# A change to a kernel

A Trainium2 kernel in raw Bass. Each change is traced through the code before it is run; then its result is given, and at the end why.

## The inputs

From the reference program:

~~~python
D_MODEL = 1024
BATCH = 1
SEQ = 256
DEPTH = 1
CHUNK = 64
POOL_GROUPS = 4
POOL_WINDOWS = (2, 4, 8, 16)
POOL_WIDTH = D_MODEL // 2
POOL_GROUP_DIM = POOL_WIDTH // POOL_GROUPS
SB_HEAD_DIM = 64
SB_HEADS = D_MODEL // 128
SB_WIDTH = SB_HEADS * SB_HEAD_DIM
SB_BLOCK = 128
MEM_LEN = 256
X_HEADS = 4
X_HEAD_DIM = D_MODEL // 16
X_WIDTH = X_HEADS * X_HEAD_DIM
N_BRANCHES = 3
D_FF = -(-8 * D_MODEL // (3 * 256)) * 256
RMS_EPS = 1e-6
IN_WIDTH = POOL_WIDTH + 3 * SB_WIDTH + X_WIDTH + N_BRANCHES * D_MODEL
HEAD_DIM = 64
MOBA_HEADS = 8
MOBA_BLOCK = 256
MOBA_TOPK = 3
DSA_HEADS = 8
DSA_MAX_TOPK = 256
IDX_HEADS = 8
IDX_DIM = 64
N_GROUPS = 4
EXPERTS_PER_GROUP = 8
N_EXPERTS = N_GROUPS * EXPERTS_PER_GROUP
EXPERT_TOPK = 2
EXPERT_FF = 512
DISPATCH_BLOCK = 256
Q_CHUNK = 128
ROPE_THETA = 10000.0
NEG = -1e30
MOBA_WIDTH = MOBA_HEADS * HEAD_DIM
DSA_WIDTH = DSA_HEADS * HEAD_DIM
IDX_SCALE = (IDX_HEADS * IDX_DIM) ** -0.5
IN_COLS = sum(IN_SIZES)
def setup_inputs(seed=0):
    out = dict(first_inputs(seed))
    for name, value in second_inputs(seed + 1).items():
        if name != "x":
            out[name + "_2"] = value
    return out
def setup_inputs(seed=0):
    import zlib
    import numpy as np
    out = dict(_drawn_inputs(seed))
    spreads = {}
    factors = {'pool_scale': 2.792,
     'norm_mem': 6.942,
     'norm_ffn_post': 3.063,
     'g_mix_2': 4.26,
     'g_ffn_2': 4.033,
     'b_group_2': 8.0,
     'b_expert_2': 16.01,
     'g_final_2': 8.093}
    for name, (base, spread) in spreads.items():
        noise = np.random.default_rng([zlib.crc32(name.encode()), seed]).standard_normal(out[name].shape)
        drawn = base * np.exp(spread * noise) if base else spread * noise
        out[name] = __import__('jax').numpy.asarray(drawn.astype(out[name].dtype))
    for name, factor in factors.items():
        out[name] = (out[name] * factor).astype(out[name].dtype)
    return out
~~~

## The kernel

This version passes the check below. Parts that the changes do not touch are left out, as marked.

~~~python
import numpy as np
import concourse.bass as bass
from concourse import mybir
F32 = mybir.dt.float32
F32R = mybir.dt.float32r
I32 = mybir.dt.int32
ACT = mybir.ActivationFunctionType
ALU = mybir.AluOpType
AX = mybir.AxisListType
P = 128
T = 256
TB = T // P
D = 1024
KC = D // P
DH = 64
# ... lines 16 to 19 left out
UC = 256
# ... lines 21 to 28 left out
SLOTS = 32
CHOICE_WARM = 10
QUAD = 4
# ... lines 32 to 80 left out
    def add(name, w, c0, kc=KC, cols=UC, k0=0, **more):
        src = w[k0 * P:(k0 + kc) * P, c0:c0 + cols].rearrange("(c p) n -> p c n", p=P)
# ... lines 83 to 106 left out
        src = down[i * UC:(i + 1) * UC, :].rearrange("(c p) n -> p c n", p=P)
# ... lines 108 to 115 left out
    src = w2.rearrange("(c p) n -> p c n", p=P)
# ... lines 117 to 139 left out
    first = {}
# ... lines 141 to 238 left out
def layers_kernel(nc, a, table, windows, out):
# ... lines 240 to 243 left out
    NF = FF // UC
# ... lines 245 to 251 left out
    SLOT_B = 4 * UNIT
    arena_at = at
    arena = put("arena", [P, 12, UNIT], F32)
    ring = arena[:, 1:4, :]
    split_at = at
    w_split = put("w_split", [P, 3, 2, UNIT], F32R)
    w_hi, w_lo = w_split[:, :, 0, :], w_split[:, :, 1, :]
# ... lines 259 to 261 left out
    x_hi, x_lo = x_both[:, :, 0, :], x_both[:, :, 1, :]
# ... lines 263 to 274 left out
    vec = put("vec", [P, 44], F32)
    ones_r = put("ones", [P, P], F32R)
    ones = ones_r[:, :].bitcast(F32)
    stat = put("stat", [P, 8, 8], F32)
# ... lines 279 to 290 left out
    ident = const("ident")
    temp_at = arena_at + 4 * SLOT_B
    temp_end = arena_at + 12 * SLOT_B
    where = temp_at
    def temp(name, shape, dt=F32, at_=None):
        nonlocal where
        if at_ is None:
            at_ = where
            where += 4 * int(np.prod(shape[1:]))
            assert where <= temp_end, name
        return nc.alloc_sbuf_tensor_at(name, shape, dt, offset=at_)
# ... lines 302 to 312 left out
    xq = temp("xq", [P, 2, T])
    mk = temp("mk", [P, 2, T])
    mv = temp("mv", [P, TB, T])
    gates_at = where
    gates = temp("gates", [P, 24, T])
    win = temp("win", [P, 4, CAUSAL], at_=arena_at)
    pool_w_sb = temp("pool_w_sb", [P, 4, P])
    mixed = temp("mixed", [P, 4, T], at_=gates_at + 16384 + 1024)
    x_f = temp("x_f", [P, KC, T], at_=gates_at)
# ... lines 322 to 327 stand in the diff
    silu_g = temp("silu_g", [P, 2 * T], at_=heads_end)
    act_f = temp("act_f", [P, 2 * T], at_=heads_end + 2048)
    low_g, low_u = (temp(f"low_{n}", [P, 2 * T], at_=heads_end + 4096 + 2048 * i) for i, n in enumerate("gu"))
    where = heads_end
    kb, qb = (temp(n, [P, 4, T]) for n in ("kb", "qb"))
    vb = temp("vb", [P, TB, 512])
    ki = temp("ki", [P, T])
    score = temp("score", [P, CAUSAL])
# ... lines 336 to 385 left out
    ps = nc.alloc_psum_tensor("ps", [P, 8, 512], F32)
    bank_of, banks_of, bank_before = {}, {}, {}
# ... lines 388 to 401 left out
        bank_of[u], banks_of[u], bank_before[u] = banks[0], banks, [last_in.get(bank) for bank in banks]
        for i, bank in enumerate(banks):
# ... lines 404 to 414 left out
    even_w, odd_w = ([even_w3[:, :, :] if s is None else slots(s, b) for s, b in zip(at3, (KC, KC, 4))]
                     for at3 in SLOT_OF)
    fourth_w = [extra_w1[:, :, :], extra_w3[:, :, :], even_w[2]]
    third_w = [t[:, :, :].rearrange("p s (c n) -> p (s c) n", c=b // 2) for t, b in zip(third, (KC, KC, 4))]
    def sem(name):
        return nc.alloc_semaphore(name)
    landed = [sem(f"unit_landed{i}") for i in range(3)]
    hi_ready, lo_ready = sem("w_hi_ready"), sem("w_lo_ready")
# ... lines 423 to 428 stand in the diff
    in_mem, in_rows, in_ident, in_table, in_win, in_mix = (
        sem(f"in_{n}") for n in ("mem", "rows", "ident", "table", "windows", "mix"))
    in_x = [sem("in_x0"), sem("in_x1")]
# ... lines 432 to 437 left out
    row_done, f_ready, xh_ready, x_ready = sem("rstd_row_done"), sem("x_f_ready"), sem("x_hi_ready"), sem("x_ready")
# ... lines 439 to 448 left out
    sq_done, mean_done, root_done, norm_T = (sem(n) for n in ("sq_done", "mean_done", "rstd_done", "norm_T"))
    pool_w, pool_mixed, pool_p, pool_out = (sem(n) for n in ("pool_w", "pool_mixed", "pool_p", "pool_out"))
    z_done, prep_done, exp_done, mid_ready, mid_done, expo_ready, soft_full, soft_high, right_ready, o_done, pair_out = (
        sem(n) for n in ("z_done", "prep_done", "exp_done", "mid_ready", "mid_done", "expo_ready", "soft_full", "soft_high",
                         "right_ready", "o_done", "pair_out"))
# ... lines 454 to 486 left out
    def wait_out(eng, u, half=1):
# ... lines 488 to 507 left out
    first = {}
# ... lines 509 to 516 left out
            eng.wait_ge(piece_done, m + 1 - sum(v < u for v in piece_at))
        else:
            eng.wait_ge(unit_done, u + 1)
    N_ROPE = len(rope_of)
# ... lines 521 to 526 stand in the diff
    def chunks_of(x, j):
        return x[:, 4 * (j // 2):4 * (j // 2) + 4, P * (j % 2):P * (j % 2) + P]
    def in_chunks(bank):
        return ps[:, bank, :].rearrange("p (a b) -> p a b", a=4)
# ... lines 531 to 539 left out
    def _(sp):
        def load(u):
            if u >= 3:
                sp.wait_ge(lo_ready, u - 2)
            kc, cols = units[u]["kc"], units[u]["cols"]
            dst = ring[:, u % 3, 0:kc * cols].rearrange("p (c n) -> p c n", c=kc)
# ... lines 546 to 556 stand in the diff
            load(u)
        sp.dma_start(mem_tok[:, :, :], a["mem"][0].rearrange("(b p) n -> p b n", p=P)).then_inc(in_mem, 16)
        for u in range(4, S2 + 3):
            load(u)
        up_v = a["w_ffn_in"][0].rearrange("(c p) n -> p c n", p=P)
        down_v = a["w_ffn_out"][0].rearrange("(c p) n -> p c n", p=P)
        with sp.Fori(2, NF - 1) as i:
            addresses = [sp.snap(i * UC), sp.snap(i * UC + FF), sp.snap(i * 2 - 2)]
            freed = [sp.snap(i * 3 + (S2 - 3 + j - 2)) for j in range(3)]
            for j in range(3):
                s = (S2 + j) % 3
                sp.wait_ge(lo_ready, freed[j])
                if j < 2:
                    dst = ring[:, s, :].rearrange("p (c n) -> p c n", c=KC)
                    src = up_v[:, :, bass.ds(addresses[j], UC)]
                else:
                    dst = ring[:, s, :].rearrange("p (c n) -> p c n", c=2)
                    src = down_v[:, bass.ds(addresses[j], 2), :]
                sp.dma_start(dst, src).then_inc(landed[s], 16)
# ... lines 576 to 578 left out
        def expert_load(e, places, which, landing):
            src = sources[which][:, bass.ds(e, 1), :, :].rearrange("p e c n -> p (e c) n")
            sp.dma_start(places[which], src).then_inc(landing, 16)
        def half_load(which, half, e=0):
            n = (KC, KC, 4)[which] // 2
            part = slice(n * half, n * half + n)
            landing = (first_half, landed_w[0])[half][which]
            sp.dma_start(even_w[which][:, part, :], sources[which][:, e, part, :]).then_inc(landing, 16)
# ... lines 587 to 606 left out
        sp.wait_ge(lo_ready, U - 2)
# ... lines 608 to 610 left out
        sp.wait_ge(lo_ready, U)
# ... lines 612 to 621 left out
        for half in range(2):
# ... lines 623 to 655 left out
        for tb in range(TB):
# ... lines 657 to 660 left out
    def _(pool):
# ... lines 662 to 669 left out
        def inverse_root_by_block(n):
            event = post_event[n]
# ... lines 672 to 677 left out
        pool.wait_ge(landed[4 % 3], landings(4))
        pool.dma_start(win[:, :, :], windows).then_inc(in_win, 16)
        inverse_root(1)
        pool.wait_ge(landed[6 % 3], landings(6))
        pool.dma_start(prob_b[0][:, 0:2 * P], table[:, 0:2 * P]).then_inc(in_table, 16)
        pool.dma_start(tab[:, 0:rest - 2 * P], table[:, 2 * P:rest]).then_inc(in_table, 16)
        def add_branch(g, b, j, ended, m):
            total = g[:, 2 * j:2 * j + 2, :].rearrange("p a b -> p (a b)")
            part = g[:, 8 * b + 2 * j:8 * b + 2 * j + 2, :].rearrange("p a b -> p (a b)")
            pool.wait_ge(piece_out, m + 1)
            nc.gpsimd.tensor_tensor(total, total, part, ALU.add).then_inc(ended, 1)
# ... lines 689 to 715 left out
    def _(pe):
# ... lines 717 to 721 left out
        def unit(u):
            x = units[u]
            kc, cols, s = x["kc"], x["cols"], u % 3
# ... lines 725 to 728 left out
            pe.wait_ge(lo_ready, u + 1)
# ... lines 730 to 733 left out
            for before in bank_before[u]:
                if before is not None:
                    wait_out(pe, *before)
# ... lines 737 to 743 stand in the diff
            if u >= 2:
                pe.wait_ge(lo_ready, u + 1)
            for k in range(TB * 4):
                tb, c = (k % TB, k // TB) if u == 0 else (k // 4, k % 4)
                if j == 0 and c == 0 and bank_before[u][tb] is not None:
# ... lines 749 to 753 left out
                if u == out20 + 2 and c == 2:
                    turn_residual(tb)
                if u == out20 + 3 and (tb, c) == (0, 2):
# ... lines 757 to 765 stand in the diff
                             hi[:, c, :], lo[:, c, :], j == 0 and c == 0, j == 1 and c == 3)
                if j == 1 and k == 3:
                    last.then_inc(tok_half, 1)
            last.then_inc(unit_done, 1)
        def merge_unit(u, hi, lo):
            x, m0 = units[u], piece_at[u]
            kc, o = x["kc"], x["o0"]
            for i in range(len(x["js"])):
# ... lines 774 to 785 left out
                col = slice(2 * UC * (i // 2), 2 * UC * (i // 2) + 2 * UC)
# ... lines 787 to 800 left out
        def turn_sum(j, layer):
            pe.wait_ge((pool_sum, dve_sum)[j // 2], 2 * layer + j % 2 + 1)
            for i in range(4):
                last = nc.tensor.transpose(ps[:, 2 + j, P * i:P * i + P],
                                           half_of((gates, gates2)[layer], j)[:, P * i:P * i + P], ident)
            last.then_inc(sum_T, 1)
        def dense(x, bank, hi, lo, part_ready=None):
            kc, cols = x["kc"], x["cols"]
            a_hi, a_lo, o = x_hi, x_lo, 0
            if x["name"] in ("mk", "mv"):
                a_hi, a_lo, o = o_hi, o_lo, x.get("o0", 0)
            blocks = cols // P if x["form"] == "B" else TB
# ... lines 813 to 819 stand in the diff
                    n = 1 - n
                stop = k == kc * blocks - 1 or c == kc - 1 and not by_chunk
                if x["form"] == "A":
                    tok = slice(P * n, P * n + P)
                    last = three(ps[:, bank, cols * n:cols * n + cols], a_hi[:, o + c, tok], a_lo[:, o + c, tok],
                                 hi[:, c, :], lo[:, c, :], start, stop)
                elif x["name"] in ("g", "u"):
                    col = slice(P * n, P * n + P)
# ... lines 828 to 830 left out
                elif x["form"] == "B":
                    col = slice(P * n, P * n + P)
                    last = three(ps[:, bank, T * n:T * n + T], hi[:, c, col], lo[:, c, col],
                                 a_hi[:, o + c, :], a_lo[:, o + c, :], start, stop)
                else:
                    col = slice(P, P + 8) if n else slice(0, P)
# ... lines 837 to 839 left out
        def down(i, hi, lo):
            first, end = isinstance(i, int) and i == 0, isinstance(i, int) and i == NF - 1
            pe.wait_ge(act_ready, i + 1)
            o = 2 if end else 0
            for k in range(2 * TB):
                tb, half = divmod(k, 2)
                for c in range(2):
                    tok, col = slice(P * tb, P * tb + P), slice(512 * half, 512 * half + 512)
# ... lines 848 to 852 left out
        def triple(i):
            for j in range(3):
                x, s = units[S2 + j], (S2 + j) % 3
                pe.wait_ge(lo_ready, i * 3 + (S2 - 3 + j + 1))
# ... lines 857 to 864 left out
        after_norm = (first["p"], first["mk"], first["g"], first["kiwi"])
        def row(n):
            pe.wait_ge(root_done, mean_turn[norm_event[n]])
            for tb in range(TB):
                scale = stat[:, norm_event[n], 6 + tb:7 + tb].to_broadcast([P, P])
                last = mm(ps[:, (6, 6, 7, 2)[n], P * tb:P * tb + P], scale, ident, start=True, stop=True)
            last.then_inc(row_done, 1)
# ... lines 872 to 885 stand in the diff
                keep_warm(9, 0)
# ... lines 887 to 901 stand in the diff
                pe.wait_ge(in_rows, 80)
                pe.wait_ge(vec_ready, 1)
                nc.tensor.transpose(ps[:, 7, 0:44], rows[:, :], ident[0:44, 0:44]).then_inc(vec_T, 1)
                for g in range(4):
                    turn_over(mem_tok, g)
        def scores(k, lo):
# ... lines 908 to 910 left out
            bank = 4 + k % 2
# ... lines 912 to 922 left out
        def middle(k, lo):
# ... lines 924 to 926 left out
            m, src = ps[:, (6, 2)[k % 2], :], prob_b[k % 2]
# ... lines 928 to 961 left out
        def route_logits(r):
# ... lines 963 to 966 left out
            for c in range(4 * half, 4 * half + 4):
                last = mm(ps[:, 6 + tb, 0:36], n3T[:, r % 2, c % 4, :], w_route[:, c, :], start=c == 0,
                          stop=c == KC - 1)
            if r < 2:
                last.then_inc(logit_part, 1)
            if r == 3:
                last.then_inc(logit_done, 1)
        for step, *arg in plan:
# ... lines 975 to 990 stand in the diff
                row(arg[0])
                wait_out(pe, first["kiwi"])
                for tb in range(TB):
                    last = nc.tensor.transpose(ps[:, 3, 8 * tb:8 * tb + 8], score_b[0][0:8, P * tb:P * tb + P],
                                               ident[0:8, 0:8])
# ... lines 996 to 1006 left out
            elif step == "pool_window":
                wait_out(pe, first["p"] + 1)
                pe.wait_ge(in_win, 16)
                pe.wait_ge(f_ready, 1)
                for g in range(4):
                    dst = ps[:, 6, T * g:T * g + T] if g < 2 else ps[:, 7, T * (g - 2):T * (g - 2) + T]
                    col = slice(P * g, P * g + P)
# ... lines 1014 to 1016 left out
            elif step == "pool_mix":
                pe.wait_ge(in_table, 32)
                pe.wait_ge(pool_mixed, 1)
                pe.wait_ge(in_mix, 16)
# ... lines 1021 to 1024 left out
            elif step == "heads":
                s_, m_, v_ = arg
                lo = 0 if max(s_ + m_ + v_) < 12 else 12
                if 0 in s_:
                    wait_out(pe, first["xq"])
                    pe.wait_ge(pool_out, 1)
                if 8 in s_:
                    wait_out(pe, first["mv"])
                if 12 in s_:
                    pe.wait_ge(rope_done, N_ROPE)
                    wait_out(pe, first["va"] + 1)
# ... lines 1036 to 1056 left out
            elif step == "index":
                pe.wait_ge(rope_done, 3)
                for i in (arg[0], arg[0] + 1):
                    p0 = DH * (i % 2)
                    q, kk, bank = qi[p0:p0 + DH, i // 2, :], ki[p0:p0 + DH, :], 4 + i % 2
# ... lines 1062 to 1085 left out
        def quad_body(q):
# ... lines 1087 to 1119 left out
            def add_to_tokens(e):
# ... lines 1121 to 1126 left out
                for tb in range(TB):
                    for g in range(4):
                        part = slice(SLOTS * g, SLOTS * g + SLOTS)
# ... lines 1130 to 1172 left out
    def _(act):
        chain = [0]
        fn = nc.scalar.activation
        def link(ins):
            chain[0] += 1
            ins.then_inc(act_chain, 1)
            act.wait_ge(act_chain, chain[0])
        nc.scalar.add_instruction(mybir.InstLoadActFuncSet(act_func_set_id=EXP_AND_LN, ins=[], outs=[],
                                                           name=nc.get_next_instruction_name()))
        act.dma_start(rows[0:8, :], a["norm_mix_pre"][0].rearrange("(r n) -> r n", n=P)).then_inc(in_pre, 16)
        r = 8
# ... lines 1184 to 1190 stand in the diff
                split_one(next_split[0])
                next_split[0] += 1
        def split_one(u):
            x = units[u]
            n = x["kc"] * x["cols"]
            if u >= 3:
                act.wait_ge(unit_done, u - 2)
            act.wait_ge(landed[u % 3], landings(u))
            fn(w_hi[:, u % 3, 0:n], ring[:, u % 3, 0:n], ACT.Copy).then_inc(hi_ready, 1)
        def split_ffn(i, j):
# ... lines 1201 to 1205 left out
            act.wait_ge(landed[s], i * 16 + (landings(S2 + 3 + j + 2) - 32))
            fn(w_hi[:, s, :], ring[:, s, :], ACT.Copy).then_inc(hi_ready, 1)
        tokens = {"p": p_tok, "v": v1, "vb": vb, "va": va}
        def evacuate(u):
# ... lines 1210 to 1212 left out
            if name in tokens or name in ("gate", "gate2"):
                if j == 0:
                    return
                event = norm_event[0 if u < G0 else 3]
                act.wait_ge(root_done, mean_turn[event])
                for tb in range(TB):
# ... lines 1219 to 1221 left out
                    fn(dst, ps[:, banks_of[u][tb], :], ACT.Copy,
                       scale=stat[:, event, 6 + tb:7 + tb]).then_inc(tok_out, 1)
                return
            act.wait_ge(unit_done, u + 1)
            if name == "mk":
                fn(mk[:, 2 * j:2 * j + 2, :].rearrange("p a b -> p (a b)"), full, ACT.Copy).then_inc(out_act, 1)
# ... lines 1228 to 1230 left out
            elif name == "kiwi":
                act.wait_ge(sq_done, 4)
                link(fn(score_b[0][0:8, 0:T], full[0:8, T:2 * T], ACT.Copy, scale=512.0 ** -0.5))
                fn(rope_h[0][:, 0:T], full[:, 0:T], ACT.Copy).then_inc(rope_hi, 1)
            elif name in ROPED:
# ... lines 1236 to 1239 left out
                fn(rope_h[r % 2][:, :], full, ACT.Copy).then_inc(rope_hi, 1)
            else:
                raise ValueError(name)
        def squares(event, src, ready, junk=junk):
            for tb in range(TB):
# ... lines 1245 to 1259 stand in the diff
               x_f[:, 2 * g:2 * g + 2, :].rearrange("p a b -> p (a b)"), ACT.Copy).then_inc(xh_ready, 1)
        def squares_of_block(n, tb):
            act.wait_ge(h_tok[tb], 4 * (n - 2) + 4)
            ins = fn(junk[:, :], h[:, tb, :], ACT.Square, accum_out=stat[:, norm_event[n], tb:tb + 1])
            link(ins) if tb == 0 else ins.then_inc(sq_done, 1)
        def scores(k):
            s = k % 2
            if kind(k) == "sb":
# ... lines 1268 to 1272 left out
                fn(score_b[s][:, 0:CAUSAL], score_b[s][:, 0:CAUSAL], ACT.Ln, bias=1.0).then_inc(exp_done, 1)
            else:
                act.wait_ge(prep_done, k + 1)
                scale = 1.0 if kind(k) == "x" else 0.125
                c = (0, T, 2 * T) if kind(k) == "x" else (0, P, CAUSAL)
                src = ps[:, 4 + s, :] if kind(k) == "x" else score_b[s]
                for tb in range(TB):
                    ins = fn(prob_b[s][:, c[tb]:c[tb + 1]], src[:, c[tb]:c[tb + 1]], ACT.Exp,
                             bias=softmax[:, 8 * s + tb:8 * s + tb + 1], scale=scale,
                             accum_out=softmax[:, 8 * s + 2 + tb:8 * s + 3 + tb])
                    link(ins) if tb == 0 else ins.then_inc(exp_done, 1)
        def middle(k):
            if k >= 12:
                act.wait_ge(mid_done, k + 1)
                fn(right_b[k % 2][:, 0:CAUSAL], ps[:, (6, 2)[k % 2], 0:CAUSAL], ACT.Copy).then_inc(right_ready, 1)
            if kind(k) == "sb":
                act.wait_ge(expo_ready, k + 1)
                fn(right_b[k % 2][:, 0:CAUSAL], expo_b[k % 2][:, 0:CAUSAL], ACT.Exp).then_inc(right_ready, 1)
        def soft_high_part(k):
            if kind(k) == "sb":
                act.wait_ge(soft_full, k + 1)
                fn(soft_h[k % 2][:, :], score_b[k % 2][:, 0:CAUSAL], ACT.Copy).then_inc(soft_high, 1)
        used = 0
# ... lines 1296 to 1310 stand in the diff
            elif step == "memory":
                if arg[0] >= 0:
                    memory_hi(arg[0])
            elif step == "residual":
# ... lines 1315 to 1317 left out
                else:
                    for k in range(2 * TB):
# ... lines 1320 to 1324 left out
                        fn(junk[:, 0:512], ps[:, 4 + k, :], ACT.Square, accum_out=sq_part[:, tb, half:half + 1])\
                            .then_inc(sq_half, 1)
                        act.wait_ge(sq_half, k + 1)
# ... lines 1328 to 1336 stand in the diff
            elif step == "unit":
                u = arg[0]
                used = u + 1
# ... lines 1340 to 1349 left out
                elif units[u]["name"] == "out2":
                    half = units[u]["p"]
                    for tb in range(TB if units[u]["j"] else 0):
                        part = h[:, tb, 512 * half:512 * half + 512]
# ... lines 1354 to 1364 left out
            elif step == "sigmoid":
                wait_out(act, (first["merge"], second_merge)[arg[0]] - 1)
                g = (gates, gates2)[arg[0]]
                for b, j in arg[1]:
                    part = g[:, 8 * b + 2 * j:8 * b + 2 * j + 2, :].rearrange("p a b -> p (a b)")
                    fn(part, part, ACT.Sigmoid).then_inc(sig_ready, 1)
            elif step == "finish":
                j = arg[0]
                act.wait_ge(sum_T, (0 if used <= G0 else 4) + j + 1)
                fn(chunks_of(x_hi if used <= G0 else sum_hi2, j), in_chunks(2 + j), ACT.Copy).then_inc(sum_hi, 1)
            elif step == "row":
                pass
            elif step == "pool_window":
                act.wait_ge(pool_w, 1)
                for b in range(2):
                    ins = fn(mixed[:, 2 * b:2 * b + 2, :].rearrange("p a b -> p (a b)"), ps[:, 6 + b, :], ACT.Copy)
                    link(ins) if b == 0 else ins.then_inc(pool_mixed, 1)
# ... lines 1382 to 1388 left out
            elif step == "index":
                for i in (arg[0], arg[0] + 1):
# ... lines 1391 to 1393 left out
                    fn(score_b[i % 2][:, 0:CAUSAL], ps[:, 4 + i % 2, 0:CAUSAL], ACT.Relu).then_inc(ix_relu, 1)
# ... lines 1395 to 1420 left out
        for tb in range(TB):
# ... lines 1422 to 1427 left out
        def quad_body(q):
# ... lines 1429 to 1431 left out
            for e in range(QUAD):
                act.wait_ge(e_up, e0 + (e + 1))
                fn(silu_e[:, :], ps[:, 6, 0:P], ACT.Silu).then_inc(e_silu, 1)
                if e == 0:
                    act.wait_ge(gt_done, q + 1)
                    fn(gate_T[:, 0:2, :].rearrange("p a b -> p (a b)"), ps[:, 4, :], ACT.Copy).then_inc(gt_ready, 1)
                act.wait_ge(e_y, e0 + (e + 1))
                fn(y_part[:, e % 2, :], ps[:, 7, 0:UC], ACT.Copy).then_inc(e_yA, 1)
# ... lines 1440 to 1445 left out
        for i in range(2):
            if i:
                act.wait_ge(gain_high, 1)
            for tb in range(TB):
                ins = fn(y_quad[:, 512 * i:512 * i + 512].rearrange("p (a b) -> p a b", a=2),
                         ps[:, 2 * i:2 * i + 2, T * tb:T * tb + T], ACT.Square, accum_out=sq_part[:, tb, i:i + 1])
                link(ins) if tb == 0 else ins.then_inc((sq_low, sq_all)[i], 1)
        act.wait_ge(root_done, mean_turn[last_event])
        act.wait_ge(fin_gain, 1)
        fn(n3[:, 0, :], n3[:, 0, :], ACT.Copy, scale=stat[:, last_event, 6:7]).then_inc(fin_ready[0], 1)
    @block.vector
    def _(dve):
        chain = [0]
        v = nc.vector
        def link(ins):
            chain[0] += 1
            ins.then_inc(dve_chain, 1)
            dve.wait_ge(dve_chain, chain[0])
# ... lines 1464 to 1468 left out
        def split_one(u):
            n = units[u]["kc"] * units[u]["cols"]
            dve.wait_ge(hi_ready, u + 1)
            v.tensor_tensor(w_lo[:, u % 3, 0:n], ring[:, u % 3, 0:n], w_hi[:, u % 3, 0:n].bitcast(F32),
                            ALU.subtract).then_inc(lo_ready, 1)
        def split_ffn(i, j):
# ... lines 1475 to 1478 left out
            dve.wait_ge(hi_ready, i * 3 + (S2 - 3 + j + 3))
            v.tensor_tensor(w_lo[:, s, :], ring[:, s, :], w_hi[:, s, :].bitcast(F32), ALU.subtract)\
                .then_inc(lo_ready, 1)
# ... lines 1482 to 1486 left out
        def gather_squares(event, n):
            link(v.tensor_reduce(stat[:, event, 0:2], sq_part[:, :, 0:n], AX.X, ALU.add))
            mean_square(event)
            dve.wait_ge(root_done, mean_turn[event])
        def take_row(n):
            dve.wait_ge(row_done, n + 1)
            ins = v.tensor_copy((first_row if n == 0 else rstd_row)[:, :], ps[:, (6, 6, 7, 2)[n], 0:T])
            if n == 0:
                ins.then_inc(first_kept, 1)
                dve.wait_ge(first_kept, 1)
            elif n < 3:
                link(ins)
# ... lines 1499 to 1513 stand in the diff
            dve.wait_ge(norm_T, 4 + g + 1)
            for c in (2 * g, 2 * g + 1):
                ins = v.scalar_tensor_tensor(x_f[:, c, :], ps[:, 2 + g, T * (c % 2):T * (c % 2) + T],
                                             vec[:, gain_at[1] + c:gain_at[1] + c + 1], rstd_row[:, :], ALU.mult,
# ... lines 1518 to 1524 stand in the diff
        row_twice = rstd_row[:, :].unsqueeze(1).to_broadcast([P, 2, T])
        def halves(x):
            return x.rearrange("p (a b) -> p a b", a=2)
        def mean_of_block(n, tb):
            event = post_event[n]
            link(v.tensor_reduce(stat[:, event, tb:tb + 1], sq_part[:, tb, 0:2], AX.X, ALU.add))
            v.tensor_scalar(stat[:, event, 2 + tb:3 + tb], stat[:, event, tb:tb + 1], 1.0 / D, EPS, ALU.mult, ALU.add)\
                .then_inc(post_mean, 1)
        def add_block(n, tb, *gs):
            dve.wait_ge(post_root, TB * n + tb + 1)
            for g in gs:
                cols = slice(UC * g, UC * g + UC)
# ... lines 1537 to 1549 stand in the diff
                add_block(0, 1, 0, 1, 2, 3)
                for g in range(4):
                    low(0, g)
            else:
                def gained(k):
                    tb, half = divmod(k, 2)
                    cols = slice(512 * half, 512 * half + 512)
                    v.tensor_tensor(y_tok[:, tb, cols], ps[:, 4 + k, :], gain_rows[1][:, cols], ALU.mult)\
# ... lines 1558 to 1576 left out
            dve.wait_ge(sq_done, n + 3)
# ... lines 1578 to 1580 left out
        def maxima(k):
            kd, z, s = kind(k), ps[:, 4 + k % 2, :], k % 2
            dve.wait_ge(z_done, k + 1)
            if kd != "sb":
# ... lines 1585 to 1587 left out
                else:
                    hide = const("hide") if kd == "moba" else score[:, :]
                    for tb, (c0, c1) in enumerate(columns):
                        link(v.tensor_tensor_reduce(out=score_b[s][:, c0:c1], in0=z[:, c0:c1],
                                                    in1=hide[:, c0:c1], scale=1.0, scalar=-3e38, op0=ALU.add,
                                                    op1=ALU.max,
                                                    accum_out=softmax[:, 8 * s + 4 + tb:8 * s + 5 + tb]))
                v.tensor_scalar(softmax[:, 8 * s:8 * s + 2], softmax[:, 8 * s + 4:8 * s + 6],
                                -1.0 if kd == "x" else -0.125, None, ALU.mult).then_inc(prep_done, 1)
# ... lines 1597 to 1603 left out
        def take_middle(k):
            m = ps[:, (6, 2)[k % 2], :]
            dve.wait_ge(mid_done, k + 1)
            if kind(k) == "sb":
                v.tensor_tensor(expo_b[k % 2][:, 0:CAUSAL], expo_b[k % 2][:, 0:CAUSAL], m[:, 0:CAUSAL],
                                ALU.subtract).then_inc(expo_ready, 1)
# ... lines 1610 to 1618 left out
        def weights(k):
# ... lines 1620 to 1626 left out
            else:
                cut = (0, T, 2 * T) if kd == "x" else (0, P, CAUSAL)
                link(v.reciprocal(softmax[:, 8 * s + 6:8 * s + 8], softmax[:, 8 * s + 2:8 * s + 4]))
                for tb in range(TB):
                    part = prob_b[s][:, cut[tb]:cut[tb + 1]]
# ... lines 1632 to 1672 left out
        def rope(r, u):
# ... lines 1674 to 1683 left out
            v.tensor_tensor(dst, expo_b[s][:, 0:n], right_b[s][:, 0:n], ALU.add).then_inc(rope_done, 1)
        def ffn():
            def gate(i, done):
# ... lines 1687 to 1690 left out
                v.tensor_tensor(halves(silu_g[:, :]), ps[:, 0:2, 0:T], halves(low_g[:, :]), ALU.add).then_inc(gate_read, 1)
                dve.wait_ge(gate_read, i + 1)
                v.tensor_tensor(halves(silu_g[:, :]), halves(silu_g[:, :]), row_twice, ALU.mult).then_inc(gate_out, 1)
            def up(i, done):
                dve.wait_ge(unit_done, done)
                dve.wait_ge(up_low, i + 1)
                v.tensor_tensor(halves(act_f[:, :]), ps[:, 2:4, 0:T], halves(low_u[:, :]), ALU.add).then_inc(up_read, 1)
                dve.wait_ge(up_read, i + 1)
                v.tensor_tensor(halves(act_f[:, :]), halves(act_f[:, :]), row_twice, ALU.mult).then_inc(out_dve, 1)
                dve.wait_ge(out_dve, i + (outs(G0 - 1, True) + 1))
                dve.wait_ge(out_act, i + (outs(G0 - 1, False) + 1))
                v.tensor_tensor(act_f[:, :], act_f[:, :], silu_g[:, :], ALU.mult).then_inc(up_out, 1)
                dve.wait_ge(up_out, i + 1)
            def parts(i):
# ... lines 1705 to 1708 left out
                v.tensor_tensor(lo, act_f[:, :], hi.bitcast(F32), ALU.subtract).then_inc(act_ready, 1)
# ... lines 1710 to 1729 left out
        def take_turned(r):
# ... lines 1731 to 1734 left out
            v.tensor_tensor(n3T[:, r % 2, :, :], in_chunks(4 + r % 2),
                            vec[:, at_r:at_r + 4].unsqueeze(2).to_broadcast([P, 4, P]), ALU.mult).then_inc(route_out, 1)
        v.memset(ones, 1.0).then_inc(ones_ready, 1)
        dve.wait_ge(ones_ready, 1)
        used = 0
        for step, *arg in plan:
            if step == "norm" and arg[0] == 0:
# ... lines 1742 to 1754 stand in the diff
                g = arg[0]
                if g < 0:
                    dve.wait_ge(vec_T, 2)
                    link(v.tensor_copy(vec[:, 8:44], ps[:, 7, 8:44]))
                    dve.wait_ge(sq_done, 2)
                    mean_square(norm_event[1])
# ... lines 1761 to 1781 left out
            elif step == "unit":
# ... lines 1783 to 1795 left out
                if units[u]["name"] == "out" and units[u]["j"]:
# ... lines 1797 to 1799 left out
                    cols = slice(512 * half, 512 * half + 512)
# ... lines 1801 to 1809 left out
                elif units[u]["name"] == "out2" and units[u]["j"]:
# ... lines 1811 to 1813 left out
                    cols = slice(512 * half, 512 * half + 512)
                    for tb in range(TB):
                        dve.wait_ge(*((unit_done, u + 1) if tb else (tok_half, wide_pair[u] + 1)))
                        part = h[:, tb, cols]
# ... lines 1818 to 1897 left out
        for tb in range(TB):
# ... lines 1899 to 1915 left out
        for tb in range(TB):
            link(v.max(best8[:, tb, :], masked_e[:, tb, 0:EXPERTS]))
        link(v.tensor_copy(top2[:, :, 0:2], best8[:, :, 0:2]))
        for tb in range(TB):
# ... lines 1920 to 2034 left out
~~~

## The check

Each version is built for the chip and then run in the instruction-level simulator with its race detector on. The run must end, and the outputs must be finite and agree with the reference within bounds. A version can fail by a data race, a semaphore race, a deadlock, NaN or inf, wrong values, a read of memory that it has not written, or a refusal by the build. The simulator fills memory that was never written with NaN and refuses most reads of bytes that still belong to an earlier tile.

## Change 1, to the kernel above

~~~diff
--- before.py
+++ after.py
@@ -322,6 +322,7 @@
     rstd_row = temp("rstd_row", [P, T], at_=arena_at + 6144)
     first_row = temp("first_row", [P, T], at_=arena_at + 7168)
     junk = temp("junk", [P, D], at_=temp_at)
+    junk2 = temp("junk2", [P, D], at_=temp_at + 8192)
     mem_tok = temp("mem_tok", [P, TB, D], at_=gates_at + 8192)
     rows = temp("rows", [44, P], at_=gates_at + 16384 + 5120)
     y_tok = temp("y_tok", [P, TB, D], at_=gates_at + 8192)
@@ -423,6 +424,7 @@
     unit_done = sem("unit_done")
     half_in = [sem("unit0_half_in"), sem("unit1_half_in")]
     hi_half, lo_half = sem("w_hi_half"), sem("w_lo_half")
+    hi_chunk, lo_chunk = sem("w_hi_chunk"), sem("w_lo_chunk")
     tok_half, tok_out = sem("wide_half_done"), sem("wide_out")
     in_pre, vec_ready, first_kept = (sem(n) for n in ("in_pre_gain", "vec_ready", "first_row_kept"))
     out_act, out_dve = sem("unit_out_act"), sem("unit_out_dve")
@@ -521,6 +523,18 @@
     gain_at, route_gain = (0, 8, 20, 28), 36
     norm_event, post_event, moe_event, last_event = (0, 1, 3, 5), (2, 4), 6, 7
     out0, out20 = first["out"], first["out2"]
+    x_before = (0, KC, KC + 4, 2 * KC + 4)
+    other_bank = 1 - bank_of[first["kiwi"]]
+    def turn_place(n, c):
+        alone = {0: (2, 3, 6, 7), 2: (2, 3, 6, 7), 3: (2, 3)}[n]
+        if c < len(alone):
+            return alone[c], 0
+        return {2: other_bank, 4: 4, 6: 5}[c // 2 * 2], T * (c % 2)
+    def turned(n, c):
+        bank, col = turn_place(n, c)
+        return ps[:, bank, col:col + T]
+    def pair_end(n, c):
+        return c + 1 if c < (2 if n == 3 else 4) else c // 2 * 2 + 2
     mean_turn = {event: n + 1 for n, event in enumerate((0, 1, 3, 5, 6, 7))}
     def half_of(g, j):
         return g[:, 2 * j:2 * j + 2, :].rearrange("p a b -> p (a b)")
@@ -546,11 +560,13 @@
             for c0, c1, src in units[u]["src"]:
                 sp.dma_start(dst[:, :, c0:c1], src).then_inc(landed[u % 3], 16)
         sp.dma_start(ident, table[:, TABLE["ident"][0]:TABLE_W]).then_inc(in_ident, 16)
-        for tb in range(TB):
-            sp.dma_start(h[:, tb, :], a["x"][0, P * tb:P * tb + P, :]).then_inc(in_x[tb], 16)
+        x_v = a["x"][0].rearrange("(b p) n -> p b n", p=P)
         for u in range(2):
             dst = ring[:, u, :].rearrange("p (c n) -> p c n", c=KC // 2)
             for half, landing in enumerate((half_in[u], landed[u])):
+                if u == 0:
+                    cols = slice(512 * half, 512 * half + 512)
+                    sp.dma_start(h[:, :, cols], x_v[:, :, cols]).then_inc(in_x[half], 16)
                 part = slice(2 * half, 2 * half + 2)
                 sp.dma_start(dst[:, part, :], units[u]["src"][0][2][:, part, :]).then_inc(landing, 16)
         for u in range(2, 4):
@@ -737,7 +753,7 @@
             part_ready = None
             if u in after_norm:
                 n = after_norm.index(u)
-                part_ready = lambda c: pe.wait_ge(x_ready, 4 * n + c // 2 + 1)
+                part_ready = lambda c: pe.wait_ge(x_ready, x_before[n] + (c // 2 if n == 1 else c) + 1)
             dense(x, bank_of[u], hi, lo, part_ready).then_inc(unit_done, 1)
         def wide_unit(u, hi, lo):
             j = units[u]["j"]
@@ -757,9 +773,14 @@
                     route_logits(1)
                 if u == out20 + 3 and (tb, c) == (1, 2):
                     turn_residual(2)
-                if u < 2 and tb == 0 and c % 2 == 0:
-                    pe.wait_ge(*((lo_ready, u + 1) if c else (lo_half, u + 1)))
-                    pe.wait_ge(x_ready, 2 * u + c // 2 + 1)
+                if u == 0 and tb == 0:
+                    if c == 2:
+                        turn_tokens(1)
+                    pe.wait_ge(*((lo_ready, 1) if c == 3 else (lo_chunk, c + 1)))
+                    pe.wait_ge(x_ready, c + 1)
+                if u == 1 and tb == 0 and c % 2 == 0:
+                    pe.wait_ge(*((lo_ready, 2) if c else (lo_half, 1)))
+                    pe.wait_ge(x_ready, c + 6)
                 tok = slice(P * tb, P * tb + P)
                 in_hi, in_lo = (sum_hi2, sum_lo2) if u >= out20 else (x_hi, x_lo)
                 last = three(ps[:, banks_of[u][tb], :], in_hi[:, 4 * j + c, tok], in_lo[:, 4 * j + c, tok],
@@ -813,7 +834,7 @@
             by_chunk = part_ready is not None
             for k in range(kc * blocks):
                 n, c = (k % blocks, k // blocks) if by_chunk else (k // kc, k % kc)
-                if by_chunk and n == 0 and c % 2 == 0:
+                if by_chunk and n == 0:
                     part_ready(c)
                 start = c == 0 and (n == 0 or not by_chunk)
                 if x["form"] == "K" and c == kc - 1:
@@ -872,14 +893,21 @@
         def keep_warm(n, bank):
             for _ in range(n):
                 mm(ps[:, bank, 0:P], ones, ones, start=True, stop=True)
-        def turn_block(src, g, tb):
+        def turn_block(src, g, tb, n=None):
             for c in (2 * g, 2 * g + 1):
-                last = nc.tensor.transpose(ps[:, 2 + g, T * (c % 2) + P * tb:T * (c % 2) + P * tb + P],
-                                           src[:, tb, P * c:P * c + P], ident)
+                bank, col = (2 + g, T * (c % 2)) if n is None else turn_place(n, c)
+                last = nc.tensor.transpose(ps[:, bank, col + P * tb:col + P * tb + P], src[:, tb, P * c:P * c + P], ident)
             return last
         def turn_over(src, g):
             turn_block(src, g, 0)
             turn_block(src, g, 1).then_inc(norm_T, 1)
+        def turn_tokens(half):
+            pe.wait_ge(in_x[half], 16)
+            for g in (2 * half, 2 * half + 1):
+                if g == 1:
+                    pe.wait_ge(vec_ready, 1)
+                turn_block(h, g, 0, 0)
+                turn_block(h, g, 1, 0).then_inc(norm_T, 1)
         def norm(n):
             if n == 0:
                 pe.wait_ge(ones_ready, 1)
@@ -887,15 +915,7 @@
                 pe.wait_ge(in_ident, 16)
                 pe.wait_ge(in_pre, 16)
                 nc.tensor.transpose(ps[:, 7, 0:8], rows[0:8, :], ident[0:8, 0:8]).then_inc(vec_T, 1)
-                for tb in range(TB):
-                    pe.wait_ge(in_x[tb], 16)
-                    for g in range(4):
-                        for c in (2 * g, 2 * g + 1):
-                            last = nc.tensor.transpose(
-                                ps[:, 2 + g, T * (c % 2) + P * tb:T * (c % 2) + P * tb + P],
-                                h[:, tb, P * c:P * c + P], ident)
-                        if tb == 1:
-                            last.then_inc(norm_T, 1)
+                turn_tokens(0)
                 keep_warm(8, 0)
             else:
                 pe.wait_ge(in_mem, 16)
@@ -975,16 +995,16 @@
             if step == "norm":
                 norm(arg[0])
             elif step == "residual":
-                spare = (5, 0)[arg[0]]
+                spare = (5, 1 - other_bank)[arg[0]]
                 keep_warm(4, spare)
                 for g in range(4):
                     if g == 2:
                         keep_warm(2, spare)
                     pe.wait_ge(h_tok[0], 4 * arg[0] + g + 1)
-                    turn_block(h, g, 0)
+                    turn_block(h, g, 0, arg[0] + 2)
                 for g in range(4):
                     pe.wait_ge(h_tok[1], 4 * arg[0] + g + 1)
-                    turn_block(h, g, 1).then_inc(norm_T, 1)
+                    turn_block(h, g, 1, arg[0] + 2).then_inc(norm_T, 1)
             elif step == "first_row":
                 row(0)
             elif step == "row":
@@ -1184,7 +1204,6 @@
         for name, n in (("norm_mem", 8), ("pool_scale", 4), ("norm_ffn_pre", 8), ("g_mix_2", 8), ("g_ffn_2", 8)):
             act.dma_start(rows[r:r + n, :], a[name][0].rearrange("(r n) -> r n", n=P)).then_inc(in_rows, 16)
             r += n
-        act.dma_start(pool_w_sb[:, :, :], a["w_pool_mix"][0].rearrange("g c d -> c g d")).then_inc(in_mix, 16)
         next_split = [0]
         def split(u):
             while next_split[0] <= min(u, U - 1):
@@ -1245,15 +1264,20 @@
                 ready(tb)
                 ins = fn(junk[:, :], src[:, tb, :], ACT.Square, accum_out=stat[:, event, tb:tb + 1])
                 link(ins) if tb == 0 else ins.then_inc(sq_done, 1)
-        def first_hi(g):
+        def first_hi(c):
+            g = c // 2
             act.wait_ge(norm_T, g + 1)
-            for c in (2 * g, 2 * g + 1):
-                ins = fn(x_hi[:, c, :], ps[:, 2 + g, T * (c % 2):T * (c % 2) + T], ACT.Copy, scale=vec[:, c:c + 1])
-            ins.then_inc(xh_ready, 1)
+            fn(x_hi[:, c, :], turned(0, c), ACT.Copy, scale=vec[:, c:c + 1]).then_inc(xh_ready, 1)
+        def split_chunk(c):
+            part = slice(512 * c, 512 * c + 512)
+            act.wait_ge((half_in[0], landed[0])[c // 2], 16)
+            fn(w_hi[:, 0, part], ring[:, 0, part], ACT.Copy).then_inc(hi_chunk if c < 3 else hi_ready, 1)
         def split_half(u, half):
             part = slice(UNIT // 2 * half, UNIT // 2 * half + UNIT // 2)
             act.wait_ge((half_in[u], landed[u])[half], 16)
             fn(w_hi[:, u, part], ring[:, u, part], ACT.Copy).then_inc((hi_half, hi_ready)[half], 1)
+        def square_block(event, src, tb):
+            return fn(junk[:, :], src[:, tb, :], ACT.Square, accum_out=stat[:, event, tb:tb + 1])
         def memory_hi(g):
             act.wait_ge(f_ready, g + 1)
             fn(o_hi[:, 2 * g:2 * g + 2, :].rearrange("p a b -> p (a b)"),
@@ -1296,15 +1320,19 @@
         for step, *arg in plan:
             if step == "norm" and arg[0] == 0:
                 act.wait_ge(vec_ready, 1)
-                for g in range(2):
-                    first_hi(g)
-                    split_half(0, g)
-                for g in range(2, 4):
-                    first_hi(g)
                 for half in range(2):
+                    for c in (2 * half, 2 * half + 1):
+                        first_hi(c)
+                        split_chunk(c)
+                for half in range(2):
+                    first_hi(4 + 2 * half)
+                    first_hi(5 + 2 * half)
                     split_half(1, half)
                 next_split[0] = 2
-                squares(norm_event[0], h, lambda tb: act.wait_ge(in_x[tb], 16))
+                act.wait_ge(in_x[0], 16)
+                act.wait_ge(in_x[1], 16)
+                square_block(norm_event[0], h, 0).then_inc(sq_done, 1)
+                act.dma_start(pool_w_sb[:, :, :], a["w_pool_mix"][0].rearrange("g c d -> c g d")).then_inc(in_mix, 16)
             elif step == "norm":
                 act.wait_ge(in_mem, 16)
                 squares(norm_event[1], mem_tok, lambda tb: None)
@@ -1328,9 +1356,8 @@
                 for g in range(4):
                     act.wait_ge(norm_T, 4 * n + g + 1)
                     for c in (2 * g, 2 * g + 1):
-                        ins = fn(x_hi[:, c, :], ps[:, 2 + g, T * (c % 2):T * (c % 2) + T], ACT.Copy,
-                                 scale=vec[:, gain_at[n] + c:gain_at[n] + c + 1])
-                    ins.then_inc(xh_ready, 1)
+                        fn(x_hi[:, c, :], turned(n, c), ACT.Copy,
+                           scale=vec[:, gain_at[n] + c:gain_at[n] + c + 1]).then_inc(xh_ready, 1)
                 if arg[0] == 1:
                     squares_of_block(n, 0)
                 squares_of_block(n, 1)
@@ -1499,15 +1526,18 @@
             else:
                 ins.then_inc(row_kept, 1)
                 dve.wait_ge(row_kept, 1)
-        def first_low(g):
-            dve.wait_ge(xh_ready, g + 1)
-            for c in (2 * g, 2 * g + 1):
-                ins = v.scalar_tensor_tensor(x_lo[:, c, :], ps[:, 2 + g, T * (c % 2):T * (c % 2) + T], vec[:, c:c + 1],
-                                             x_hi[:, c, :].bitcast(F32), ALU.mult, ALU.subtract)
-            ins.then_inc(x_ready, 1)
+        def first_low(c):
+            dve.wait_ge(xh_ready, pair_end(0, c))
+            v.scalar_tensor_tensor(x_lo[:, c, :], turned(0, c), vec[:, c:c + 1],
+                                   x_hi[:, c, :].bitcast(F32), ALU.mult, ALU.subtract).then_inc(x_ready, 1)
+        def split_chunk(c):
+            part = slice(512 * c, 512 * c + 512)
+            dve.wait_ge(*((hi_chunk, c + 1) if c < 3 else (hi_ready, 1)))
+            v.tensor_tensor(w_lo[:, 0, part], ring[:, 0, part], w_hi[:, 0, part].bitcast(F32), ALU.subtract)\
+                .then_inc(lo_chunk if c < 3 else lo_ready, 1)
         def split_half(u, half):
             part = slice(UNIT // 2 * half, UNIT // 2 * half + UNIT // 2)
-            dve.wait_ge((hi_half, hi_ready)[half], u + 1)
+            dve.wait_ge((hi_half, hi_ready)[half], u + half)
             v.tensor_tensor(w_lo[:, u, part], ring[:, u, part], w_hi[:, u, part].bitcast(F32), ALU.subtract)\
                 .then_inc((lo_half, lo_ready)[half], 1)
         def memory_full(g):
@@ -1518,7 +1548,7 @@
                                              ALU.mult)
                 link(ins) if c % 2 == 0 else ins.then_inc(f_ready, 1)
         def memory_lo(g):
-            dve.wait_ge(xh_ready, 4 + g + 1)
+            dve.wait_ge(xh_ready, x_before[1] + g + 1)
             part = slice(2 * g, 2 * g + 2)
             v.tensor_tensor(flat(o_lo[:, part, :]), flat(x_f[:, part, :]), flat(o_hi[:, part, :]).bitcast(F32),
                             ALU.subtract).then_inc(x_ready, 1)
@@ -1537,13 +1567,12 @@
                 v.scalar_tensor_tensor(h[:, tb, cols], y_tok[:, tb, cols], stat[:, post_event[n], 6 + tb:7 + tb],
                                        h[:, tb, cols], ALU.mult, ALU.add).then_inc(h_tok[tb], 1)
         def low(n, g):
-            dve.wait_ge(xh_ready, 4 * (n + 2) + g + 1)
             for c in (2 * g, 2 * g + 1):
                 at_c = gain_at[n + 2] + c
-                ins = v.scalar_tensor_tensor(x_lo[:, c, :], ps[:, 2 + g, T * (c % 2):T * (c % 2) + T],
-                                             vec[:, at_c:at_c + 1], x_hi[:, c, :].bitcast(F32), ALU.mult,
-                                             ALU.subtract)
-            ins.then_inc(x_ready, 1)
+                dve.wait_ge(xh_ready, x_before[n + 2] + pair_end(n + 2, c))
+                v.scalar_tensor_tensor(x_lo[:, c, :], turned(n + 2, c),
+                                       vec[:, at_c:at_c + 1], x_hi[:, c, :].bitcast(F32), ALU.mult,
+                                       ALU.subtract).then_inc(x_ready, 1)
         def post(n):
             if n == 0:
                 wait_out(dve, out0 + 3)
@@ -1742,13 +1771,18 @@
                 dve.wait_ge(vec_T, 1)
                 v.tensor_copy(vec[:, 0:8], ps[:, 7, 0:8]).then_inc(vec_ready, 1)
                 dve.wait_ge(vec_ready, 1)
-                for g in range(2):
-                    first_low(g)
-                    split_half(0, g)
-                for g in range(2, 4):
-                    first_low(g)
-                    split_half(1, g - 2)
+                for c in range(4):
+                    first_low(c)
+                    split_chunk(c)
+                for half in range(2):
+                    first_low(4 + 2 * half)
+                    first_low(5 + 2 * half)
+                    split_half(1, half)
                 next_split[0] = 2
+                dve.wait_ge(in_x[0], 16)
+                dve.wait_ge(in_x[1], 16)
+                link(v.tensor_tensor_reduce(out=junk2[:, :], in0=h[:, 1, :], in1=h[:, 1, :], scale=1.0, scalar=0.0,
+                                            op0=ALU.mult, op1=ALU.add, accum_out=stat[:, norm_event[0], 1:2]))
                 dve.wait_ge(sq_done, 1)
                 mean_square(norm_event[0])
             elif step == "memory":
~~~

### Trace

1. Hunks in order.
 - `junk2`, 4096 bytes at `temp_at + 8192`.
 - Semaphores `hi_chunk`, `lo_chunk`.
 - `x_before = (0, 8, 12, 20)`, `turn_place`, `turned`, `pair_end`, `other_bank`.
 - SP loads x by column halves into `in_x[half]`, interleaved with unit 0's halves.
 - PE: `x_ready` waits per chunk, `turn_tokens(1)` inside unit 0, residual turns through `turn_place`, warm bank `1 - other_bank`.
 - ACT: the `pool_w_sb` DMA moves later; `first_hi(c)`, `split_chunk`, one Square of h block 0.
 - DVE: `first_low(c)`, `split_chunk`, `split_half` thresholds, `memory_lo`, `low`, and a `tensor_tensor_reduce` for block 1.

2. `junk2`: UNIT is 8*256 = 2048, so a slot is 8192 bytes and `junk2` fills `temp_at`+8192..12288. `junk` ends at +4096. `mem_tok` lies at `gates_at + 8192`, and `gates_at` is at least 6144 past `temp_at`, so it starts at +14336 or later. Which tensor of the left-out lines shares these bytes is not printed. Could such a tensor be written first or concurrently? The DVE write is followed by `link`, then `mean_square`. ACT token evacuations wait `root_done`, which depends on that mean. The table DMA waits `landed[0]` at unit 6's count; SP issues `load(6)` only after `lo_ready` 4, a DVE increment later in program order. The visible writers are ordered.

3. x load: `h[:, :, cols]` carries both token blocks of 512 columns. `turn_tokens(0)` waits `in_x[0]` and reads columns 0..511 (g=0,1); `turn_tokens(1)` waits `in_x[1]` and reads 512..1023. ACT's Square of block 0 and DVE's reduction of block 1 span both halves, and each engine waits for both semaphores. Each semaphore gets one DMA of 16. Closed.

4. Banks for n=0: c=0..3 use 2, 3, 6, 7 at column 0; c=4,5 use 4; c=6,7 use 5. Bank 7 also holds the gain transpose that DVE copies. g=1 is the first write to bank 7 after it, and `pe.wait_ge(vec_ready, 1)` precedes it; `vec_ready` is incremented by that copy, which needs only `vec_T` 1, already issued. No collision and no cycle. Unit 0's banks are in left-out lines; nothing printed puts them in 4..7, and the warm matmuls go to bank 0.

5. ACT against DVE in a bank: `first_low(0)` waits `xh_ready` 1 while ACT moves on to bank 3. c=3 waits 4. c=4 waits `pair_end` = 6, so ACT has left bank 4; c=6 waits 8. PE against the readers: `norm_T` 1 comes after c=0,1 of both blocks, while PE's next writes go to banks 6 and 7. The readers of c=2 wait `norm_T` 2.

6. Does moving the second turn into unit 0 make a cycle? For unit 0, tb = k%2 and c = k//2. PE at c=0 waits `lo_chunk` 1, `x_ready` 1; at c=1, 2 and 2. ACT does hi(0), chunk(0), hi(1), chunk(1), hi(2), chunk(2), hi(3), chunk(3) with `norm_T` 1 and 2 only. DVE follows on `xh_ready` 1..4, `hi_chunk` 1..3 and `hi_ready` 1. PE therefore reaches c=2, turns g=2,3, and `norm_T` reaches 3 and 4. ACT then does hi(4), hi(5). At c=3 PE waits `lo_ready` 1, `x_ready` 4. A `first_row` step ahead of unit 0 would block, because `root_done` now needs ACT and DVE past chunk 7; the plan's order is left out and nothing printed places it there.

7. Unit 1: `lo_half` is now incremented only by unit 1's first half, so the wait is 1; DVE waits `hi_half` 1 (u+half = 1) and `hi_ready` 2 (1+1). PE at c=0 reads x chunks 4,5 under `x_ready` 6, at c=2 chunks 6,7 under 8. Exact.

8. Ring reuse: SP loads unit 3 into slot 0 after `lo_ready` 1, set by DVE's chunk 3, which follows DVE's chunks 0..2 and ACT's `hi_ready`. The Trainium skill's tensor page states that ACT and DVE queues are strict FIFO. `landed[0]` at 16 cannot be met by unit 3, whose load comes after that wait.

9. Mean: `sq_done` used to be incremented once for norm 0 and still is, by ACT's block 0. DVE links its own `stat[..., 1:2]` before `mean_square`. The reduction takes two SBUF inputs of the same start partition, multiply then add, into an SBUF output: the form already used in `maxima`. Its start value is 0.0. Later thresholds 2 and n+3 hold.

10. Counts: the first norm gives 8 on `xh_ready` and `x_ready`, memory gives 4, so 12; norm 2 gives 8, so 20; norm 3 ends at 28. `memory_lo` waits 8+g+1. `part_ready` for n=1 gives 8+c//2+1, for n=2 12+c+1 (13..20), for n=3 20+c+1 (21..28). The call precedes the `n = 1 - n` swap and fires on the first block of each chunk. `norm_T` still grows by four per norm.

11. Memory turns use banks 2..5 again. If they follow unit 1 on PE, its `x_ready` 8 proves that both engines have read the earlier turns, and bank 7's c=3 was read by `x_ready` 4. The plan between the two is not printed, but the old order needed the same drain.

12. Residual 0 (n=2): banks 2, 3, 6, 7, 4, 5. Could `out` still be read from 6 or 7? PE waits `h_tok[0]`, which DVE raises after its own reads of `out` from 6 and 7. Warm bank 5 is written before g=3 uses it. `row(2)` writes bank 7, which holds c=3: it waits `root_done`, which needs DVE's mean, computed after all `low` calls and `sq_done`. The FFN's down matmuls in 4..7 wait `act_ready`, later still.

13. Residual 1 (n=3): c=0,1 in 2 and 3, c=2,3 in `other_bank`, c=4..7 in 4 and 5. Kiwi must sit in bank 0 or 1 for `other_bank` to exist; its assignment is left out. FFN gates read 0 and 1, and PE passed `act_ready` for the last one, so both are free. Kiwi writes its own bank, not `other_bank`, while chunks are being read. `pair_end(3, 2)` = 4 covers the shared bank. `row(3)` in bank 2 waits for the root, after `low`.

14. The `pool_w_sb` DMA still gives `in_mix` 16, issued before ACT's first evacuation; PE waits on it at `pool_mix`. `in_rows` keeps its five DMAs, 80.

15. Weighing: no fault is established. The riskiest access is the turn into banks 6 and 7, closed by `vec_ready`, `h_tok[0]` and the root chain before each `row`. The remaining doubt is hidden bank assignments, the plan order, and the tensor under `junk2`. The forecast is a pass.

Verdict before the run: it passes the check (chance of passing: 77 in 100).

### Result

The version passed the check.

## Why change 1 passed

A near version failed with a data race:

~~~text
PsumBankConflict: PSUM bank conflict (core 0): DVE READ(ps) and the earlier Activation READ(ps) both use PSUM bank 2, partitions 0-31, and nothing orders them: the earlier instruction is Activation instruction #9 and engine DVE is only synchronized with Activation instructions through #7.
Prior Instruction I-5067 : ACT Activation wait:S[norm_T]>=1 out=[dt.float32r@x_both_51_set+512:[[4096, 128], [1, 256]]] in=[dt.float32@ps_set+1280:[[4096, 128], [1, 256]], 0, dt.float32@vec_59_set+1:[[44, 128], [1, 1]], 0] func=ActivationFunctionType.Copy  update:S[x_hi_ready]++1
[cut]
~~~

From that version to this one (the hunks that bear on the fault; one other is left out):

~~~diff
--- before.py
+++ after.py
@@ -525,4 +525,15 @@
     out0, out20 = first["out"], first["out2"]
     x_before = (0, KC, KC + 4, 2 * KC + 4)
+    other_bank = 1 - bank_of[first["kiwi"]]
+    def turn_place(n, c):
+        alone = {0: (2, 3, 6, 7), 2: (2, 3, 6, 7), 3: (2, 3)}[n]
+        if c < len(alone):
+            return alone[c], 0
+        return {2: other_bank, 4: 4, 6: 5}[c // 2 * 2], T * (c % 2)
+    def turned(n, c):
+        bank, col = turn_place(n, c)
+        return ps[:, bank, col:col + T]
+    def pair_end(n, c):
+        return c + 1 if c < (2 if n == 3 else 4) else c // 2 * 2 + 2
     mean_turn = {event: n + 1 for n, event in enumerate((0, 1, 3, 5, 6, 7))}
     def half_of(g, j):
@@ -883,8 +894,8 @@
             for _ in range(n):
                 mm(ps[:, bank, 0:P], ones, ones, start=True, stop=True)
-        def turn_block(src, g, tb):
+        def turn_block(src, g, tb, n=None):
             for c in (2 * g, 2 * g + 1):
-                last = nc.tensor.transpose(ps[:, 2 + g, T * (c % 2) + P * tb:T * (c % 2) + P * tb + P],
-                                           src[:, tb, P * c:P * c + P], ident)
+                bank, col = (2 + g, T * (c % 2)) if n is None else turn_place(n, c)
+                last = nc.tensor.transpose(ps[:, bank, col + P * tb:col + P * tb + P], src[:, tb, P * c:P * c + P], ident)
             return last
         def turn_over(src, g):
@@ -894,5 +905,8 @@
             pe.wait_ge(in_x[half], 16)
             for g in (2 * half, 2 * half + 1):
-                turn_over(h, g)
+                if g == 1:
+                    pe.wait_ge(vec_ready, 1)
+                turn_block(h, g, 0, 0)
+                turn_block(h, g, 1, 0).then_inc(norm_T, 1)
         def norm(n):
             if n == 0:
@@ -988,8 +1002,8 @@
                         keep_warm(2, spare)
                     pe.wait_ge(h_tok[0], 4 * arg[0] + g + 1)
-                    turn_block(h, g, 0)
+                    turn_block(h, g, 0, arg[0] + 2)
                 for g in range(4):
                     pe.wait_ge(h_tok[1], 4 * arg[0] + g + 1)
-                    turn_block(h, g, 1).then_inc(norm_T, 1)
+                    turn_block(h, g, 1, arg[0] + 2).then_inc(norm_T, 1)
             elif step == "first_row":
                 row(0)
@@ -1254,6 +1268,5 @@
             g = c // 2
             act.wait_ge(norm_T, g + 1)
-            fn(x_hi[:, c, :], ps[:, 2 + g, T * (c % 2):T * (c % 2) + T], ACT.Copy, scale=vec[:, c:c + 1])\
-                .then_inc(xh_ready, 1)
+            fn(x_hi[:, c, :], turned(0, c), ACT.Copy, scale=vec[:, c:c + 1]).then_inc(xh_ready, 1)
         def split_chunk(c):
             part = slice(512 * c, 512 * c + 512)
@@ -1344,5 +1357,5 @@
                     act.wait_ge(norm_T, 4 * n + g + 1)
                     for c in (2 * g, 2 * g + 1):
-                        fn(x_hi[:, c, :], ps[:, 2 + g, T * (c % 2):T * (c % 2) + T], ACT.Copy,
+                        fn(x_hi[:, c, :], turned(n, c), ACT.Copy,
                            scale=vec[:, gain_at[n] + c:gain_at[n] + c + 1]).then_inc(xh_ready, 1)
                 if arg[0] == 1:
@@ -1515,6 +1528,6 @@
                 dve.wait_ge(row_kept, 1)
         def first_low(c):
-            dve.wait_ge(xh_ready, c + 1)
-            v.scalar_tensor_tensor(x_lo[:, c, :], ps[:, 2 + c // 2, T * (c % 2):T * (c % 2) + T], vec[:, c:c + 1],
+            dve.wait_ge(xh_ready, pair_end(0, c))
+            v.scalar_tensor_tensor(x_lo[:, c, :], turned(0, c), vec[:, c:c + 1],
                                    x_hi[:, c, :].bitcast(F32), ALU.mult, ALU.subtract).then_inc(x_ready, 1)
         def split_chunk(c):
@@ -1557,6 +1570,6 @@
             for c in (2 * g, 2 * g + 1):
                 at_c = gain_at[n + 2] + c
-                dve.wait_ge(xh_ready, x_before[n + 2] + c + 1)
-                v.scalar_tensor_tensor(x_lo[:, c, :], ps[:, 2 + g, T * (c % 2):T * (c % 2) + T],
+                dve.wait_ge(xh_ready, x_before[n + 2] + pair_end(n + 2, c))
+                v.scalar_tensor_tensor(x_lo[:, c, :], turned(n + 2, c),
                                        vec[:, at_c:at_c + 1], x_hi[:, c, :].bitcast(F32), ALU.mult,
                                        ALU.subtract).then_inc(x_ready, 1)
~~~

The easiest break was ACT and DVE reading one PSUM bank together. ACT writes `x_hi[:, c, :]` from the turned chunk, and DVE rereads that chunk for `x_lo` while ACT goes on to the next.

In the near version both chunks of a pair sat in bank `2 + c // 2`, yet DVE waited only for `c + 1`. The message names ACT #9. Its input `ps_set+1280` is 2*512 + 256, so bank 2, column 256: chunk 1. DVE was synchronized through #7, likely chunk 0's copy. The DVE read is not named; likely it is `first_low(0)`.

Here `turn_place(0, c)` puts chunks 0 to 3 in banks 2, 3, 6 and 7, one each, so a wait of c + 1 is enough. Chunks 4,5 and 6,7 still share banks 4 and 5, and `pair_end` makes DVE wait for 6 and 8, after ACT's last read of that bank. For n = 3 only chunks 0 and 1 are alone; chunks 2 and 3 share `other_bank` and wait for 4 past `x_before`.

The rule comes from the message: two engines' unordered accesses to one bank conflict, reads included. The Trainium skill's PSUM page says the same of the chip, per bank and 32-partition quadrant, with `PSUM_COLLISION` and wrong data. Not run on a chip.

The trace in hindsight. The forecast was right. Step 5 decided it, with step 13 covering the shared `other_bank`: "c=3 waits 4. c=4 waits `pair_end` = 6". Step 15 ranks the turn into banks 6 and 7 riskiest; the near run points to the ACT and DVE pair of step 5.

Step 9 is false in "the form already used in `maxima`": there `in0` is `z`, in PSUM, with `ALU.add` and `ALU.max`; here both inputs are slices of `h` in SBUF, with `ALU.mult` and `ALU.add`.

Steps 2, 4, 6, 11 and 13 rested on left-out lines: the tensor under `junk2`, unit 0's banks, the plan order and kiwi's bank. For the simulator, the pass settles these doubts.

To carry over. When a wait on another engine's reads is made finer, from a pair of chunks to one chunk, check which chunks still share a PSUM bank: unless the two engines' reads are ordered in another way, the second engine must wait for the first engine's last read of that bank, even if both only read.
